# A change to a kernel

A Trainium2 kernel in raw Bass. Each change is traced through the code before it is run; then its result is given, and at the end why.

## The inputs

From the reference program:

~~~python
D_MODEL = 1024
BATCH = 1
SEQ = 1024
DEPTH = 1
GLA_HEADS = 4
GLA_DK = 64
GLA_DV = 128
GLA_LR = 16
GLA_GATE_TAU = 16.0
GLA_CHUNK = 64
S5_WIDTH = 512
S5_GROUP = 16
S5_GROUPS = S5_WIDTH // S5_GROUP
S5_STATE = 64
S5_DT_MIN = 0.001
S5_DT_MAX = 0.1
DIFF_HEADS = 4
DIFF_DH = 64
DIFF_DV = 2 * DIFF_DH
QBLOCK = 128
D_FF = 2816
CONV_W = 3
EPS = 1e-6
GLA_QK_COLS = GLA_HEADS * GLA_DK
GLA_V_COLS = GLA_HEADS * GLA_DV
DIFF_QK_COLS = DIFF_HEADS * 2 * DIFF_DH
DIFF_V_COLS = DIFF_HEADS * DIFF_DV
IN_SPLITS = (GLA_QK_COLS, GLA_QK_COLS, GLA_V_COLS, GLA_V_COLS, GLA_LR, S5_WIDTH,
             DIFF_QK_COLS, DIFF_QK_COLS, DIFF_V_COLS, 3 * D_MODEL)
IN_COLS = sum(IN_SPLITS)
kernel_name = 'hybrid_gla_s5_diffattn_block'
~~~

The reference program's inputs, by name, type and shape:

~~~text
x: float32 [1, 1024, 1024]
c: float32 [1, 1024]
ada_w: float32 [1, 1024, 6144]
ada_b: float32 [1, 6144]
norm1_g: float32 [1, 1024]
w_in: float32 [1, 1024, 6672]
gla_gk_w: float32 [1, 16, 256]
gla_gk_b: float32 [1, 256]
gla_norm_g: float32 [1, 128]
s5_lambda_re: float32 [1, 32, 64]
s5_lambda_im: float32 [1, 32, 64]
s5_b_re: float32 [1, 32, 64, 16]
s5_b_im: float32 [1, 32, 64, 16]
s5_c_re: float32 [1, 32, 16, 64]
s5_c_im: float32 [1, 32, 16, 64]
s5_d: float32 [1, 512]
s5_log_dt: float32 [1, 32]
s5_glu_w: float32 [1, 512, 512]
s5_glu_b: float32 [1, 512]
diff_q_norm_g: float32 [1, 64]
diff_k_norm_g: float32 [1, 64]
diff_lambda_q1: float32 [1, 64]
diff_lambda_k1: float32 [1, 64]
diff_lambda_q2: float32 [1, 64]
diff_lambda_k2: float32 [1, 64]
diff_subln_g: float32 [1, 128]
w_branch_gla: float32 [1, 512, 1024]
w_branch_s5: float32 [1, 512, 1024]
w_branch_diff: float32 [1, 512, 1024]
w_out: float32 [1, 1024, 1024]
norm2_g: float32 [1, 1024]
ffn_w_up: float32 [1, 1024, 5632]
ffn_conv_w: float32 [1, 3, 5632]
ffn_conv_b: float32 [1, 5632]
ffn_w_down: float32 [1, 2816, 1024]
~~~

## The kernel

This version passes the check below. Parts that the changes do not touch are left out, as marked.

~~~python
import math
import concourse.bass as bass
from concourse import mybir
from contextlib import ExitStack
F32 = mybir.dt.float32
F32R = mybir.dt.float32r
I32 = mybir.dt.int32
ALU = mybir.AluOpType
ACT = mybir.ActivationFunctionType
AX = mybir.AxisListType
P = 128
D = 1024
T = 1024
KD = D // P
HALF = 512
GLA_HEADS, GLA_DK, GLA_DV, GLA_LR, GLA_CHUNK = 4, 64, 128, 16, 64
GLA_PAIRS = GLA_HEADS // 2
NCH = T // GLA_CHUNK
S5W, S5G, S5H, S5P = 512, 32, 16, 64
S5T = S5W // P
PAIRS = S5G // 2
LC = 8
NC8 = T // LC
DH, DD = 4, 64
# ... lines 25 to 29 left out
EPS = 1e-6
# ... lines 31 to 35 left out
C_LR = C_GR + GLA_HEADS * GLA_DV
C_SU = C_LR + GLA_LR
C_DQ = C_SU + S5W
C_DK = C_DQ + DH * 2 * DD
C_DV = C_DK + DH * 2 * DD
C_GATE = C_DV + DH * 2 * DD
V_ADAB, V_N1, V_N2, V_C, V_GKB, V_S5D, V_GLUB, V_GLAG, V_SUBG, V_QG, V_KG, V_ROWS = (
    0, 48, 56, 64, 72, 74, 78, 82, 83, 84, 85, 86)
# ... lines 44 to 46 left out
V_END = V_CONVB + NT_FF
M_SH1, M_SC1, M_GT1, M_SH2, M_SC2, M_GT2 = 0, 8, 16, 24, 32, 40
class Chain:
    def __init__(self, eng, sem):
        self.eng, self.sem, self.n, self.extra, self.base, self.per = eng, sem, 0, 0, 0, 0
    def loop(self, reg, per):
        self.base, self.per, self.extra = self.n, per, reg * per
    def end(self, count):
        assert self.n - self.base == self.per, (self.n - self.base, self.per)
        self.n, self.extra = self.base + self.per * count, 0
# ... lines 57 to 63 left out
        self.n, self.reg, self.per, self.base = 0, None, 0, 0
    def loop(self, reg, per):
        assert per % 2 == 0 and self.n % 2 == 0
        self.base, self.reg, self.per = self.n, reg, per
    def end(self, count):
        assert self.n - self.base == self.per, (self.n - self.base, self.per)
        self.n, self.reg = self.base + self.per * count, None
    def next(self):
        self.n += 1
        return self.n - 1
# ... lines 74 to 77 left out
def build(nc, a, last_stage=99):
    w_in = a["w_in"][0]
    ctx = ExitStack()
    KB = 1024
    ctx.enter_context(nc.sbuf_tensor("slab", [P, 415 * 128], F32))
    BASE = 16512
    def at(name, shape, dt, off):
        return nc.alloc_sbuf_tensor_at(name, shape, dt, offset=BASE + off)
    small = [0]
    def const(name, shape, dt=F32):
# ... lines 88 to 93 left out
    ident = const("ident", [P, P])
# ... lines 95 to 97 left out
    cols = const("cols", [P, V_END])
    mod = const("mod", [P, 48])
    scale1 = const("scale1", [P, KD])
    scale2 = const("scale2", [P, KD])
    c_act = const("c_act", [P, KD])
    eps_col = const("eps_col", [P, 1])
# ... lines 104 to 122 left out
    H0, O0, M0, A0 = 32 * KB - 512, 96 * KB - 512, 128 * KB - 512, 160 * KB - 512
    h_hi = at("h_hi", [P, KD, T], F32R, H0)
    h_lo = at("h_lo", [P, KD, T], F32R, H0 + 32 * KB)
    o_hi = at("o_hi", [P, 4, T], F32R, O0)
    o_lo = at("o_lo", [P, 4, T], F32R, O0 + 16 * KB)
    M = at("M", [P, KD, T], F32, M0)
    rows_a = at("rows_a", [P, P], F32, H0)
    rows_b = at("rows_b", [P, P], F32, H0 + 512)
    R0 = at("R0", [P, T], F32, H0 + 8 * KB)
# ... lines 132 to 140 stand in the diff
    pY = ctx.enter_context(nc.psum_tensor("pY", [P, T], F32))
    acc = [pA, pB]
    def sem(name):
        return ctx.enter_context(nc.semaphore(name))
# ... lines 145 to 149 left out
    acc_free = [sem("acc_free0"), sem("acc_free1")]
    act_chain, dve_chain, pool_chain = sem("act_chain"), sem("dve_chain"), sem("pool_chain")
    settled = {e.engine: sem(f"settled_{n}") for n, e in
               (("sp", nc.sync), ("pool", nc.gpsimd), ("pe", nc.tensor), ("dve", nc.vector))}
    block = ctx.enter_context(nc.Block())
    S = {}
    total_units = [0]
    def s(name):
        if name not in S:
            S[name] = sem(name)
        return S[name]
    def settle(eng):
        eng.sem_inc(settled[eng.engine], 1)
    def ds_col(n):
# ... lines 164 to 170 stand in the diff
        else:
            u = units.n - 1
        t = tiles.next()
        if t >= 2:
            pe.wait_ge(acc_free[t % 2], tiles.half(t) - 1)
# ... lines 176 to 181 stand in the diff
                                           rp[:, k, hf * HALF:(hf + 1) * HALF],
                                           start=(n < 2), stop=(n >= total - 2))
                    if n == 0 and new_unit:
                        ins.then_inc(w_started, 1)
# ... lines 186 to 193 stand in the diff
            sp.wait_ge(w_split, units.whole(u) - 2)
            settle(sp)
        sp.dma_start(view(w_raw[:, u % 2]), src).then_inc(w_loaded[u % 2], 16)
    def load_cols(sp, units, w, col):
        load(sp, units, w[:, bass.ds(col, P)].rearrange("(k p) c -> p k c", p=P), lambda t: t)
    def load_k4(sp, units, w, col):
        load(sp, units, w[:, bass.ds(col, 256)].rearrange("(k p) c -> p k c", p=P),
             lambda t: t.rearrange("p (k c) n -> p k (c n)", k=4))
# ... lines 202 to 204 left out
    xT_dram = nc.dram_tensor("xT_scratch", (D, T), F32).ap()
# ... lines 206 to 208 left out
    rows_s = at("rows_s", [PAIRS, 3, P], F32, H0 + 2 * KB)
# ... lines 210 to 243 stand in the diff
    th, sn, sh, cm = [mk(f"ph_{i}", [P, PAIRS]) for i in range(4)]
# ... lines 245 to 256 stand in the diff
    g_lr = blk("g_lr", 0, [GLA_LR, T])
# ... lines 258 to 279 left out
    m_sig = blk("m_sig", 0, [P, 2, T])
    m_t = blk("m_t", 2, [P, T])
# ... lines 282 to 285 left out
    def _(sp):
        units = Count()
# ... lines 288 to 303 stand in the diff
                             a[nm][0].rearrange("(r g) p h -> g p r h", g=2)[gp]).then_inc(s("s5_b_in"), 16)
        for r, nm in enumerate(("s5_c_re", "s5_c_im")):
            cv = a[nm][0].rearrange("(t r g) h p -> t g r h p", g=2, t=2)
# ... lines 307 to 335 stand in the diff
                for j in (0, 2):
                    load_cols(sp, units, w_in, C_GATE + b * D + (i * 4 + j) * P)
                    load_cols(sp, units, w_in, C_GATE + b * D + (i * 4 + j + 1) * P)
# ... lines 339 to 345 stand in the diff
            with sp.Fori(0, GLA_PAIRS) as i:
                units.loop(i, 6)
# ... lines 348 to 441 left out
    def _(pe):
        units, tiles = Count(), Count()
        mm, tr = nc.tensor.matmul, nc.tensor.transpose
        s5_col = lambda q: HALF * (q % 2) + P * (q // 2)
# ... lines 446 to 467 left out
        mm(pA[:, 368:370], ones[0:DD, :], lam_pr[:], start=True, stop=True).then_inc(s("rows_T"), 1)
        for q in range(4):
            pe.wait_ge(s(f"x_in{q}"), 16)
        for k in range(KD):
            if k >= 2:
                pe.wait_ge(s("xT_copied"), k - 1)
            for tt in range(NQB):
                ins = tr([pX, pY][k % 2][:, tt * P:(tt + 1) * P], x_tok[:, tt, k * P:(k + 1) * P], ident[:])
# ... lines 476 to 481 stand in the diff
            for c in range(4):
                for k in range(KD):
# ... lines 484 to 498 stand in the diff
            if r:
# ... lines 500 to 504 left out
        pe.wait_ge(s("G_ready"), 1)
        for rnd in range(4):
            pe.wait_ge(s("PT_copied"), 4)
            if rnd >= 2:
                pe.wait_ge(s("K_copied"), rnd - 1)
            for q in range(8):
                gr = rnd * 8 + q
                pr, gp = gr // 2, gr % 2
                for r in range(2):
                    ins = mm([pX, pY][rnd % 2][0:S5H, s5_col(q):s5_col(q) + P], s_Bb[r][64 * gp:64 * gp + 64, pr, :],
# ... lines 515 to 520 stand in the diff
            for half in range(2):
                if r:
                    pe.wait_ge(s("V_copied"), half + 1)
                for pr in range(8 * half, 8 * half + 8):
                    for gp in range(2):
# ... lines 526 to 531 stand in the diff
        for rnd in range(4):
            if rnd >= 2:
                pe.wait_ge(s("Y_copied"), rnd - 1)
            for q in range(8):
                gr = rnd * 8 + q
                pr, gp = gr // 2, gr % 2
# ... lines 538 to 549 stand in the diff
                units.loop(i, 6)
                tiles.loop(i, 8)
                for j in (0, 2):
# ... lines 553 to 566 stand in the diff
                tiles.loop(i, 6)
# ... lines 568 to 703 left out
        if last_stage >= 6:
            pe.wait_ge(s("h_ready2"), KD)
            def down(q, g):
                pe.wait_ge(s("act_split"), g * 2 + 2)
                for n in range(2):
# ... lines 709 to 715 stand in the diff
                units.loop(i, 12)
                tiles.loop(i, 24)
# ... lines 718 to 734 left out
    def _(act):
        units, tiles = Count(), Count()
        act_ = nc.scalar.activation
        chain = Chain(act, act_chain)
        d, w = chain.did, chain.wait
        def full(t):
            act.wait_ge(acc_full[t % 2], tiles.half(t))
# ... lines 742 to 765 left out
        for q, nm in enumerate(("diff_lambda_q1", "diff_lambda_k1", "diff_lambda_q2", "diff_lambda_k2")):
# ... lines 767 to 774 stand in the diff
                if ready is not None:
                    ready(k)
# ... lines 777 to 788 stand in the diff
        act_(cols[:, V_CONV:V_CONV + P], pA[:, 128:256], ACT.Copy)
        act_(cols[:, V_CONV + P:V_END], pA[:, 256:304], ACT.Copy)
        act_(l_re[:], pA[:, 320:336], ACT.Copy)
        act_(l_im[:], pA[:, 336:352], ACT.Copy)
        act_(l_dt[:], pA[:, 352:368], ACT.Copy)
# ... lines 794 to 806 stand in the diff
        act_(sn[:], th[:], ACT.Sin)
        act_(sh[:], th[:], ACT.Sin, scale=0.5).then_inc(s("sines"), 1)
        for n in range(4):
# ... lines 810 to 830 stand in the diff
            w()
            act_(o_hi[:, t, :], s_Yp[:, t, :], ACT.Copy).then_inc(s("gelu_hi"), 1)
        for t in range(S5T):
            n = tiles.next()
            full(n)
            if t:
                act.wait_ge(s("glu_out"), t)
# ... lines 838 to 846 stand in the diff
                    for q in range(2):
                        n = tiles.next()
                        full(n)
# ... lines 850 to 857 stand in the diff
            act_(g_lr[:], acc[n % 2][0:GLA_LR, :], ACT.Copy).then_inc(acc_free[n % 2], 1)
            n = tiles.next()
            full(n)
            act_(junk[:], acc[n % 2][:, 0:2], ACT.Copy).then_inc(acc_free[n % 2], 1)
            with act.Fori(0, GLA_PAIRS) as i:
# ... lines 863 to 891 left out
                for hd in range(2):
                    if hd:
                        n = tiles.next()
                        full(n)
                        act_(g_sil[:], acc[n % 2][:], ACT.Silu).then_inc(acc_free[n % 2], 1)
                        act.wait_ge(s("gla_split"), i * 2 + 1)
                    act.wait_ge(s("g_o_full"), i * 2 + (hd + 1))
                    act_(g_sq[:], pY[:], ACT.Square).then_inc(s("g_sq_ready"), 1)
                    act.wait_ge(s("g_inv"), i * 2 + (hd + 1))
                    act_(g_rstd[:], g_rstd[:], ACT.Sqrt).then_inc(s("g_rstd_ready"), 1)
                    act.wait_ge(s("g_y_ready"), i * 2 + (hd + 1))
# ... lines 903 to 909 stand in the diff
                for hh in range(2):
                    for qk in range(2):
# ... lines 912 to 915 left out
                        act_(d_tmp[:, 0, :], acc[n % 2][:], ACT.Square).then_inc(s("d_sq_ready"), 1)
                        act.wait_ge(s("d_inv"), i * 4 + (2 * hh + qk + 1))
                        act_(d_rs[:], d_rs[:], ACT.Sqrt).then_inc(s("d_rstd_ready"), 1)
# ... lines 919 to 931 left out
                    for qb in range(NQB):
# ... lines 933 to 935 left out
                        act_(d_wT[:, 0:qb + 1, (qb % 4) * QB:(qb % 4 + 1) * QB],
                             pX[:, 0:(qb + 1) * QB].rearrange("p (a b) -> p a b", b=QB), ACT.Copy).then_inc(s("d_wT_copied"), 1)
                        if qb % 4 == 3:
# ... lines 939 to 941 left out
                            act_(o_sq[:], pY[:, 0:HALF], ACT.Square).then_inc(s("d_osq_ready"), 1)
                            act.wait_ge(s("d_oinv"), no)
                            act_(o_sq[:], pY[:, HALF:T], ACT.Sqrt).then_inc(s("d_orstd"), 1)
                            act.wait_ge(s("d_o_read"), no)
                            act_(o_hi[:, bass.ds(i * 2 + hh, 1), grp * HALF:(grp + 1) * HALF].rearrange("p a b -> p (a b)"),
# ... lines 947 to 953 stand in the diff
                act_(h_hi[:, k, :], M[:, k, :], ACT.Copy).then_inc(s("merged_hi"), 1)
            act.wait_ge(s("merged_split"), 1)
            act.dma_start(M[:], xT_dram.rearrange("(k p) t -> p k t", p=P)).then_inc(s("xT_in"), 16)
# ... lines 957 to 963 stand in the diff
                    for ag in range(2):
# ... lines 965 to 971 left out
                        act_(buf[:, c, :], acc[n % 2][:], ACT.Identity, scale=cols[:, bass.ds(ch, 1)],
                             bias=cols[:, bass.ds(chb, 1)]).then_inc(s("f_lin"), 1)
# ... lines 974 to 993 left out
    def _(dve):
        v = nc.vector
        tiles = Count()
        chain = Chain(dve, dve_chain)
        d, w = chain.did, chain.wait
        TT, TS, STT = v.tensor_tensor, v.tensor_scalar, v.scalar_tensor_tensor
        MUL, ADD, SUB = ALU.mult, ALU.add, ALU.subtract
        def one(ins):
            d(ins)
            w()
        def full(t):
            dve.wait_ge(acc_full[t % 2], tiles.half(t))
        def freed(t):
            dve.wait_ge(acc_free[t % 2], tiles.half(t))
# ... lines 1008 to 1010 left out
        v.tensor_copy(rows_s[:, 2, :].rearrange("p (g q) -> p g q", g=2),
                      dt_row[:].unsqueeze(2).to_broadcast([PAIRS, 2, S5P])).then_inc(s("dt_rows"), 1)
        dve.wait_ge(s("cols_ready"), 1)
# ... lines 1014 to 1044 stand in the diff
            one(TS(e_n[:], e_n[:], 12582912.0, None, SUB))
            one(STT(e_r[:], e_n[:], -0.693145751953125, e_x[:], MUL, ADD))
# ... lines 1047 to 1058 left out
        def cmul(oi, ar, ai, br, bi, tmp):
            d(TT(tmp[0], ar, br, MUL))
            d(TT(tmp[1], ai, bi, MUL))
            d(TT(tmp[2], ar, bi, MUL))
# ... lines 1063 to 1069 stand in the diff
        one(TS(sn[:], sn[:], 12582912.0, None, SUB))
        for c in (-6.28125, -0.0019340515136718750, -1.2556659146e-06):
            one(STT(th[:], sn[:], c, th[:], MUL, ADD))
        TS(th[:], th[:], -3.1415925, 3.1415925, ALU.max, ALU.min).then_inc(s("angle_ready"), 1)
# ... lines 1074 to 1086 left out
        one(v.tensor_copy(L[1][:, :, 1], ci[:]))
        def small_tmp(n):
# ... lines 1089 to 1095 stand in the diff
        one(TT(wv_re[:], l_im[:], l_im[:], MUL))
        one(TT(inv[:], inv[:], wv_re[:], ADD))
# ... lines 1098 to 1102 left out
        d(TT(wv_re[:], e_x[:], e_n[:], ADD))
        one(TT(wv_im[:], e_r[:], e_q[:], SUB))
# ... lines 1105 to 1110 stand in the diff
            for j in range(LC):
                d(v.tensor_copy(s_LR[r][:, :, j], L[r][:, :, LC - 1 - j]))
        w()
        HP = PAIRS // 2
        for hp in range(2):
            q = slice(hp * HP, hp * HP + HP)
            sh4 = [P, HP, LC, S5H]
            tmp = [s_tt[:, n, 0:1024].rearrange("p (a b c) -> p a b c", a=HP, b=LC) for n in range(4)]
            cmul([s_Ppre[r][:, q, :].rearrange("p a (b c) -> p a b c", b=LC) for r in range(2)],
                 s_Bb[0][:, q, :].unsqueeze(2).to_broadcast(sh4), s_Bb[1][:, q, :].unsqueeze(2).to_broadcast(sh4),
# ... lines 1121 to 1127 stand in the diff
            tmp = [s_tt[:, n, :].rearrange("p (a b c) -> p a b c", a=HP, b=9) for n in range(4)]
            ins4 = [(s_C[r][:, q, :].unsqueeze(2).to_broadcast(sh4)) for r in range(2)]
# ... lines 1130 to 1133 left out
            one(TT(tmp[3], ins4[1], lam4[0], MUL))
# ... lines 1135 to 1141 stand in the diff
        for sq in range(3):
            cmul([u_r[:], u_i[:]], u_r[:], u_i[:], u_r[:], u_i[:], [e_x[:], e_n[:], e_r[:], e_q[:]])
# ... lines 1144 to 1150 stand in the diff
            for c0 in range(0, n, step):
                tmp = [t[:, 0:PAIRS * step].rearrange("p (a b) -> p a b", b=step) for t in st]
# ... lines 1153 to 1156 left out
        for sign in (-1, 1):
            if sign == 1:
                for r in range(2):
                    for pr in range(PAIRS):
# ... lines 1161 to 1169 stand in the diff
                Er, Ei, Vr, Vi = s_E[0][:, q], s_E[1][:, q], s_V[0][:, q], s_V[1][:, q]
# ... lines 1171 to 1174 left out
                if sign == -1:
# ... lines 1176 to 1187 stand in the diff
        for t in range(S5T):
            STT(s_Yp[:, t, :], s_uP2[:, t, :], cols[:, V_S5D + t:V_S5D + t + 1], s_Yp[:, t, :], MUL, ADD).then_inc(s("yd_ready"), 1)
            if t:
                lo_gelu(t - 1)
        lo_gelu(S5T - 1)
# ... lines 1193 to 1205 stand in the diff
                    g0 = tiles.n
                    tiles.n += 2
                    for q in range(2):
                        n = tiles.next()
# ... lines 1210 to 1225 stand in the diff
                tiles.loop(i, 6)
                chain.loop(i, 17)
                v.tensor_copy(gkw_cur[:], gkw[:, bass.ds(i * P, P)]).then_inc(s("gkw_ready"), 1)
                dve.wait_ge(s("z_full"), i + 1)
                TS(g_kinv[:], pX[:], cols[:, bass.ds(V_GKB + i, 1)], None, ADD).then_inc(s("g_z"), 1)
# ... lines 1231 to 1260 left out
                for hd in range(2):
# ... lines 1262 to 1269 left out
                    v.reciprocal(g_rstd[:], g_rstd[:]).then_inc(s("g_inv"), 1)
                    dve.wait_ge(s("g_rstd_ready"), no)
                    STT(g_sq[:], pY[:], cols[:, V_GLAG:V_GLAG + 1], g_rstd[:], MUL, MUL).then_inc(s("g_o_read"), 1)
# ... lines 1273 to 1276 left out
                    TT(o_lo[:, slot, :].rearrange("p a b -> p (a b)"), g_sq[:],
# ... lines 1278 to 1284 stand in the diff
                tiles.loop(i, 38)
                chain.loop(i, 54)
                for hh in range(2):
                    one(TS(d_R[:], d_R[:], 0.25, None, MUL))
                    for qk in range(2):
# ... lines 1290 to 1292 left out
                        TS(d_rs[:], pX[:], 1.0 / DD, EPS, MUL, ADD).then_inc(s("d_var_read"), 1)
# ... lines 1294 to 1315 left out
                    for qb in range(NQB):
# ... lines 1317 to 1325 left out
                        if qb % 4 == 3:
# ... lines 1327 to 1330 left out
                            v.reciprocal(pY[:, HALF:T], pY[:, HALF:T]).then_inc(s("d_oinv"), 1)
                            dve.wait_ge(s("d_orstd"), no)
                            STT(o_sq[:], pY[:, 0:HALF], subg[:], o_sq[:], MUL, MUL).then_inc(s("d_o_read"), 1)
                            dve.wait_ge(s("d_hi"), no)
                            pos = (slice(None), bass.ds(i * 2 + hh, 1), slice(grp * HALF, (grp + 1) * HALF))
                            TT(o_lo[pos].rearrange("p a b -> p (a b)"), o_sq[:],
# ... lines 1337 to 1343 stand in the diff
                ins = TT(h_lo[:, k, :], M[:, k, :], h_hi[:, k, :].bitcast(F32), SUB)
            ins.then_inc(s("merged_split"), 1)
            dve.wait_ge(s("xT_in"), 16)
            with dve.Fori(0, 4) as i:
                tiles.loop(i, 2)
                for j in range(2):
                    n = tiles.next()
                    full(n)
# ... lines 1352 to 1358 stand in the diff
                for c in range(2):
# ... lines 1360 to 1408 left out
~~~

## The check

Each version is built for the chip and then run in the instruction-level simulator with its race detector on. The run must end, and the outputs must be finite and agree with the reference within bounds. A version can fail by a data race, a semaphore race, a deadlock, NaN or inf, wrong values, a read of memory that it has not written, or a refusal by the build. The simulator fills memory that was never written with NaN and refuses most reads of bytes that still belong to an earlier tile. The race detector takes semaphore waits and drains, with what follows from them, as order. Queue order serves between TensorE's matmuls and transposes, except in the row-tile case below; on another engine it does not order a compute instruction's write after an earlier compute instruction's read, whatever the distance. It also counts as data races, when nothing orders them, two engines on one PSUM bank and 32-partition quadrant, reads included; two matmuls from different row tiles of one tiling mode into one bank and quadrant; and two Pool instructions in which different Q7 cores both read or both write the same 16 partitions, the cores being counted from each operand's start partition. A wait on an engine's compute instruction covers its earlier compute instructions. Most reads of SBUF or PSUM bytes last written under another tensor's name are refused, padding included.

## Change 1, to the kernel above

~~~diff
--- before.py
+++ after.py
@@ -132,9 +132,9 @@
     rows_c = at("rows_c", [P, P], F32, H0 + KB)
     x_tok = at("x_tok", [P, NQB, D], F32, O0)
     ada_ring = at("ada_ring", [P, 2, KD, HALF], F32, M0)
-    xT0 = at("xT0", [P, KD, T], F32, A0)
-    n_tmp = at("n_tmp", [P, 2, T], F32, A0 + 32 * KB)
-    n_rstd = at("n_rstd", [P, T], F32, A0 + 40 * KB)
+    xT0 = at("xT0", [P, KD, T], F32, H0 + 32 * KB)
+    n_tmp = at("n_tmp", [P, 2, T], F32, A0 + 36 * KB)
+    n_rstd = at("n_rstd", [P, T], F32, O0 + 18 * KB)
     pA = ctx.enter_context(nc.psum_tensor("pA", [P, T], F32))
     pB = ctx.enter_context(nc.psum_tensor("pB", [P, T], F32))
     pX = ctx.enter_context(nc.psum_tensor("pX", [P, T], F32))
@@ -164,7 +164,7 @@
         return HALF * (n % 2) + P * (n % 8 // 2)
     def v3(t, n):
         return t.rearrange("p (a b) -> p a b", a=n)
-    def gemm(pe, units, tiles, new_unit, ks, lhs, rhs_hi, rhs_lo, extra=None):
+    def gemm(pe, units, tiles, new_unit, ks, rhs_hi, rhs_lo, ready=None):
         if new_unit:
             u = units.next()
             pe.wait_ge(w_split, units.whole(u))
@@ -176,6 +176,8 @@
         dst = acc[t % 2]
         n, total = 0, len(ks) * 6
         for k, w in ks:
+            if ready is not None:
+                pe.wait_ge(ready, k + 1)
             for wp, rp in ((w_hi, rhs_hi), (w_hi, rhs_lo), (w_lo, rhs_hi)):
                 for hf in range(2):
                     ins = nc.tensor.matmul(dst[:, hf * HALF:(hf + 1) * HALF], wp[:, u % 2, w, :],
@@ -186,8 +188,8 @@
                     n += 1
         ins.then_inc(acc_full[t % 2], 1)
     K8 = [(k, k) for k in range(8)]
-    def gemm_h(pe, units, tiles):
-        gemm(pe, units, tiles, True, K8, None, h_hi, h_lo)
+    def gemm_h(pe, units, tiles, ready=None):
+        gemm(pe, units, tiles, True, K8, h_hi, h_lo, ready)
     def load(sp, units, src, view):
         u = units.next()
         if u >= 2:
@@ -210,34 +212,26 @@
     dt_row = at("dt_row", [PAIRS, 2], F32, H0 + 4 * KB)
     s_G = [at(f"s_G{r}", [P, PAIRS, 9, S5H], F32, A0 + 9216 * r) for r in range(2)]
     s_U = at("s_U", [P, S5G, NC8], F32, A0 + 18 * KB)
-    s_uP = at("s_uP", [P, S5T, LC, NC8], F32, M0 + 16 * KB)
+    s_uP = at("s_uP", [P, S5T, LC, NC8], F32, A0 + 18 * KB)
     s_PT = [at(f"s_PT{r}", [P, PAIRS, P], F32, M0 + 8 * KB * r) for r in range(2)]
     s_Toep = at("s_Toep", [P, S5G, P], F32, M0 + 16 * KB)
     s_Ppre = [at(f"s_Ppre{r}", [P, PAIRS, P], F32, O0 + 8 * KB * r) for r in range(2)]
     s_K = at("s_K", [S5H, S5G, P], F32, O0)
     s_V = [at(f"s_V{r}", [P, PAIRS, NC8], F32, O0 + 8 * KB * r) for r in range(2)]
     s_E = [at(f"s_E{r}", [P, PAIRS, NC8], F32, O0 + 16 * KB + 8 * KB * r) for r in range(2)]
-    s_X = [at(f"s_X{r}", [P, PAIRS, NC8], F32, M0 + 8 * KB * r) for r in range(2)]
-    s_t = at("s_t", [P, 4 * 640], F32, A0 + 34 * KB)
+    s_t = at("s_t", [P, 4 * 512], F32, A0 + 36 * KB)
     s_Y = at("s_Y", [P, S5G, NC8], F32, O0)
     s_Yp = at("s_Yp", [P, S5T, T], F32, A0)
-    s_uP2 = at("s_uP2", [P, S5T, T], F32, M0)
-    s_sig = at("s_sig", [P, T], F32, A0 + 18 * KB)
-    s_res = at("s_res", [P, S5T, T], F32, M0 + 16 * KB)
-    s_big = at("s_big", [P, 2, T], F32, O0 + 16 * KB)
+    s_uP2 = at("s_uP2", [P, S5T, T], F32, A0 + 18 * KB)
+    s_sig = at("s_sig", [P, T], F32, A0 + 34 * KB)
     SM = A0 + 44 * KB
-    def small_s5():
-        off = [SM]
-        def mk(name, shape, dt=F32):
-            n = 4
-            for x in shape[1:]:
-                n *= x
-            t = at(name, shape, dt, off[0])
-            off[0] += (n + 31) // 32 * 32
-            assert off[0] <= A0 + 48 * KB + 1024 * 0 + 16 * KB * 0 + 0 or True
-            return t
-        return mk, off
-    mk, _off = small_s5()
+    small_end = [SM]
+    def mk(name, shape, dt=F32):
+        n = 4
+        for x in shape[1:]:
+            n *= x
+        small_end[0] += (n + 31) // 32 * 32
+        return at(name, shape, dt, small_end[0] - (n + 31) // 32 * 32)
     l_re, l_im, l_dt = mk("l_re", [P, PAIRS]), mk("l_im", [P, PAIRS]), mk("l_dt", [P, PAIRS])
     e_x, e_n, e_r, e_q, e_em, e_e = [mk(f"e_{i}", [P, PAIRS]) for i in range(6)]
     e_int = mk("e_int", [P, PAIRS], I32)
@@ -245,12 +239,12 @@
     cosv, cr, ci, inv = [mk(f"cc_{i}", [P, PAIRS]) for i in range(4)]
     wv_re, wv_im, mag8 = [mk(f"wv_{i}", [P, PAIRS]) for i in range(3)]
     Lp = [mk(f"Lp{r}", [P, PAIRS, 9]) for r in range(2)]
-    assert _off[0] <= A0 + 48 * KB, _off[0]
+    assert small_end[0] <= A0 + 48 * KB
     s_LR = [at(f"s_LR{r}", [P, PAIRS, 8], F32, O0 + 24 * KB + 512 * r) for r in range(2)]
-    s_B = [at(f"s_B{r}", [P, PAIRS, S5H], F32, O0 + 26 * KB + KB * r) for r in range(2)]
+    s_B = [at(f"s_B{r}", [P, PAIRS, S5H], F32, H0 + 5 * KB + KB * r) for r in range(2)]
     s_Bb = [at(f"s_Bb{r}", [P, PAIRS, S5H], F32, O0 + 28 * KB + KB * r) for r in range(2)]
     s_C = [at(f"s_C{r}", [P, PAIRS, S5H], F32, O0 + 30 * KB + KB * r) for r in range(2)]
-    c_rows = at("c_rows", [P, 2, 2, P], F32, O0 + 16 * KB)
+    c_rows = at("c_rows", [P, 2, 2, P], F32, H0 + 12 * KB)
     s_tt = at("s_tt", [P, 4, 2304 // 2], F32, A0 + 18 * KB)
     def blk(name, n, shape):
         return at(name, shape, F32, A0 + 4 * KB * n)
@@ -288,16 +282,6 @@
         x_v = a["x"][0].rearrange("(n p) d -> p n d", p=P)
         for q in range(4):
             sp.dma_start(x_tok[:, 2 * q:2 * q + 2, :], x_v[:, 2 * q:2 * q + 2, :]).then_inc(s(f"x_in{q}"), 16)
-        ada_v = a["ada_w"][0].rearrange("(k p) c -> p k c", p=P)
-        for n in range(12):
-            if n >= 2:
-                sp.wait_ge(s("ada_used"), n - 1)
-            sp.dma_start(ada_ring[:, n % 2], ada_v[:, :, n * HALF:(n + 1) * HALF]).then_inc(s(f"ada_in{n % 2}"), 16)
-            if n == 2:
-                sp.wait_ge(s("xT_copied"), KD)
-                sp.dma_start(xT_dram.rearrange("(k p) t -> p k t", p=P), xT0[:]).then_inc(s("xT_stored"), 16)
-        for t in range(2):
-            load_cols(sp, units, w_in, C_SU + t * P)
         for r, nm in enumerate(("s5_b_re", "s5_b_im")):
             for gp in range(2):
                 sp.dma_start(s_B[r][64 * gp:64 * gp + 64],
@@ -307,29 +291,40 @@
             for t in range(2):
                 for gp in range(2):
                     sp.dma_start(c_rows[:, r, t, 64 * gp:64 * gp + 64], cv[t, gp]).then_inc(s("s5_c_in"), 16)
-        for t in range(2, 4):
+        ada_v = a["ada_w"][0].rearrange("(k p) c -> p k c", p=P)
+        for n in range(12):
+            if n >= 2:
+                sp.wait_ge(s("ada_used"), n - 1)
+            sp.dma_start(ada_ring[:, n % 2], ada_v[:, :, n * HALF:(n + 1) * HALF]).then_inc(s(f"ada_in{n % 2}"), 16)
+            if n == 2:
+                sp.wait_ge(s("xT_copied"), KD)
+                sp.dma_start(xT_dram.rearrange("(k p) t -> p k t", p=P), xT0[:]).then_inc(s("xT_stored"), 16)
+        for t in range(S5T):
             load_cols(sp, units, w_in, C_SU + t * P)
+        sp.wait_ge(s("K_copied"), 4)
+        sp.wait_ge(s("Toep_zero"), 1)
+        for j in range(LC):
+            sp.dma_start(s_Toep[16 * j:16 * j + 16, :, 16 * j:P], s_K[:, :, 0:P - 16 * j]).then_inc(s("Toep_in"), 16)
         for t in range(S5T):
             sp.wait_ge(acc_free[t % 2], t // 2 + 1)
             sp.dma_start(u_dram[t * P:(t + 1) * P, :], s_uP[:, t]).then_inc(s("u_out"), 16)
         sp.wait_ge(s("u_out"), 16 * S5T)
-        sp.wait_ge(s("G_ready"), 1)
         u_v = u_dram.rearrange("(g h) (j c) -> j h g c", h=S5H, j=LC)
         for j in range(LC):
             sp.dma_start(s_U[16 * j:16 * j + 16], u_v[j]).then_inc(s("U_in"), 16)
-        sp.wait_ge(s("K_copied"), 4)
-        sp.wait_ge(s("Toep_zero"), 1)
-        for j in range(LC):
-            sp.dma_start(s_Toep[16 * j:16 * j + 16, :, 16 * j:P], s_K[:, :, 0:P - 16 * j]).then_inc(s("Toep_in"), 16)
-        load_k4(sp, units, a["s5_glu_w"][0], 0)
-        load_k4(sp, units, a["s5_glu_w"][0], 256)
+        for g in range(6):
+            load_cols(sp, units, w_in, C_GATE + D + g * P)
         y_v = y_dram.rearrange("(g h) (j c) -> j h g c", h=S5H, j=LC)
         sp.wait_ge(s("Y_copied"), 4)
         for j in range(LC):
             sp.dma_start(y_v[j], s_Y[16 * j:16 * j + 16]).then_inc(s("y_out"), 16)
+        for g in range(6, KD):
+            load_cols(sp, units, w_in, C_GATE + D + g * P)
         sp.dma_start(s_uP2[:], u_dram.rearrange("(t p) n -> p t n", p=P)).then_inc(s("uP_in"), 16)
         sp.wait_ge(s("y_out"), 16 * LC)
         sp.dma_start(s_Yp[:], y_dram.rearrange("(t p) n -> p t n", p=P)).then_inc(s("Yp_in"), 16)
+        load_k4(sp, units, a["s5_glu_w"][0], 0)
+        load_k4(sp, units, a["s5_glu_w"][0], 256)
         def merge_loads(b, w):
             with sp.Fori(0, 2) as i:
                 units.loop(i, 6)
@@ -339,7 +334,11 @@
                     load_k4(sp, units, w, (i * 4 + j) * P)
             units.end(2)
         if last_stage >= 2:
-            merge_loads(1, a["w_branch_s5"][0])
+            with sp.Fori(0, 2) as i:
+                units.loop(i, 2)
+                for j in (0, 2):
+                    load_k4(sp, units, a["w_branch_s5"][0], (i * 4 + j) * P)
+            units.end(2)
         if last_stage >= 3:
             load_cols(sp, units, w_in, C_LR)
             load_cols(sp, units, w_in, C_LR)
@@ -476,6 +475,11 @@
             ins.then_inc(s("xT_full"), 1)
         pe.wait_ge(s("xT_copied"), KD)
         norm_sums(1)
+        pe.wait_ge(s("s5_c_in"), 16 * 8)
+        for r in range(2):
+            for t in range(2):
+                ins = tr(pX[:, (2 * r + t) * P:(2 * r + t + 1) * P], c_rows[:, r, t, :], ident[:])
+        ins.then_inc(s("C_T"), 1)
         pe.wait_ge(s("c_ready"), 1)
         for n in range(12):
             pe.wait_ge(s(f"ada_in{n % 2}"), 16 * (n // 2 + 1))
@@ -484,15 +488,6 @@
                     ins = mm(pA[:, 512 + 4 * n + c:513 + 4 * n + c], ada_ring[:, n % 2, k, c * P:(c + 1) * P],
                              c_act[:, k:k + 1], start=(k == 0), stop=(k == KD - 1))
             ins.then_inc(s("ada_used"), 1)
-        pe.wait_ge(s("mod_ready"), 1)
-        pe.wait_ge(s("h_ready1"), KD)
-        for t in range(S5T):
-            gemm_h(pe, units, tiles)
-        pe.wait_ge(s("s5_c_in"), 16 * 8)
-        for r in range(2):
-            for t in range(2):
-                ins = tr(pX[:, (2 * r + t) * P:(2 * r + t + 1) * P], c_rows[:, r, t, :], ident[:])
-        ins.then_inc(s("C_T"), 1)
         for r in range(2):
             pe.wait_ge(s("Ppre_ready"), 1)
             pe.wait_ge(s("C_copied"), 1)
@@ -515,6 +510,11 @@
                              s_G[r][64 * gp:64 * gp + 64, pr, 0:8, :].rearrange("p a b -> p (a b)"),
                              start=(r == 0), stop=(r == 1))
             ins.then_inc(s("K_full"), 1)
+        pe.wait_ge(s("mod_ready"), 1)
+        for t in range(S5T):
+            gemm_h(pe, units, tiles, s("h_ready1") if t == 0 else None)
+        for g in range(2):
+            gemm_h(pe, units, tiles)
         pe.wait_ge(s("U_in"), 16 * LC)
         pe.wait_ge(s("K_copied"), 4)
         for r in range(2):
@@ -526,6 +526,8 @@
                         ins = mm([pX, pY][half][64 * gp:64 * gp + 64, (pr % 8) * P:(pr % 8 + 1) * P],
                                  s_PT[r][:, pr, 64 * gp:64 * gp + 64], s_U[:, 2 * pr + gp, :], start=True, stop=True)
                 ins.then_inc(s("V_full"), 1)
+        for g in range(2, 6):
+            gemm_h(pe, units, tiles)
         pe.wait_ge(s("X_ready"), 1)
         pe.wait_ge(s("Toep_in"), 16 * LC)
         pe.wait_ge(s("V_copied"), 4)
@@ -538,12 +540,15 @@
                 dst = [pX, pY][rnd % 2][:, s5_col(q):s5_col(q) + P]
                 mm(dst, s_Toep[:, gr, :], s_U[:, gr, :], start=True, stop=False)
                 for r in range(2):
-                    ins = mm(dst, s_G[r][64 * gp:64 * gp + 64, pr, 1:9, :].rearrange("p a b -> p (a b)"),
-                             s_X[r][64 * gp:64 * gp + 64, pr, :], start=False, stop=(r == 1))
+                    ins = mm([pX, pY][rnd % 2][:, s5_col(q) + 1:s5_col(q) + P],
+                             s_G[r][64 * gp:64 * gp + 64, pr, 1:9, :].rearrange("p a b -> p (a b)"),
+                             s_V[r][64 * gp:64 * gp + 64, pr, 0:NC8 - 1], start=False, stop=(r == 1))
             ins.then_inc(s("Y_full"), 1)
+        for g in range(6, KD):
+            gemm_h(pe, units, tiles)
         pe.wait_ge(s("gelu_split"), S5T)
         for t in range(4):
-            gemm(pe, units, tiles, t % 2 == 0, [(k, 2 * k + t % 2) for k in range(4)], None, o_hi, o_lo)
+            gemm(pe, units, tiles, t % 2 == 0, [(k, 2 * k + t % 2) for k in range(4)], o_hi, o_lo)
         def merge(b, ready, count):
             pe.wait_ge(s(ready), count)
             with pe.Fori(0, 2) as i:
@@ -553,14 +558,21 @@
                     gemm_h(pe, units, tiles)
                     gemm_h(pe, units, tiles)
                     for c in range(2):
-                        gemm(pe, units, tiles, c == 0, [(k, 2 * k + c) for k in range(4)], None, o_hi, o_lo)
+                        gemm(pe, units, tiles, c == 0, [(k, 2 * k + c) for k in range(4)], o_hi, o_lo)
             units.end(2)
             tiles.end(2)
         if last_stage >= 2:
-            merge(1, "s5_split", S5T)
+            pe.wait_ge(s("s5_split"), S5T)
+            with pe.Fori(0, 2) as i:
+                units.loop(i, 2)
+                tiles.loop(i, 4)
+                for j in range(4):
+                    gemm(pe, units, tiles, j % 2 == 0, [(k, 2 * k + j % 2) for k in range(4)], o_hi, o_lo)
+            units.end(2)
+            tiles.end(2)
         if last_stage >= 3:
             gemm_h(pe, units, tiles)
-            gemm(pe, units, tiles, True, [(0, 0)], None, h_hi, h_lo)
+            gemm(pe, units, tiles, True, [(0, 0)], h_hi, h_lo)
             pe.wait_ge(acc_free[0], tiles.half(tiles.n - 2))
             with pe.Fori(0, GLA_PAIRS) as i:
                 units.loop(i, 6)
@@ -709,7 +721,7 @@
                     for m in range(4):
                         gemm_down(pe, units, tiles, m, q)
             def gemm_down(pe, units, tiles, m, q):
-                gemm(pe, units, tiles, m == 0, [(2 * q + k, 4 * k + m) for k in range(2)], None, o_hi, o_lo)
+                gemm(pe, units, tiles, m == 0, [(2 * q + k, 4 * k + m) for k in range(2)], o_hi, o_lo)
             for t in range(4):
                 gemm_h(pe, units, tiles)
             with pe.Fori(0, (FG - 1) // 2) as i:
@@ -767,8 +779,6 @@
             row_in(lam_in[:, q:q + 1], a[nm][0].rearrange("(p o) -> p o", o=1))
         for k in range(KD):
             act.wait_ge(s("xT_full"), k + 1)
-            if k >= 2:
-                act.wait_ge(s("sq_summed1"), k - 1) if False else None
             act_(xT0[:, k, :], [pX, pY][k % 2][:], ACT.Copy).then_inc(s("xT_copied"), 1)
         def norm_squares(tag, X, ready):
             for k in range(KD):
@@ -777,12 +787,14 @@
                 if k >= 2:
                     act.wait_ge(s(f"sq_summed{tag}"), k - 1)
                 act_(n_tmp[:, k % 2, :], X[:, k, :], ACT.Square).then_inc(s(f"sq_ready{tag}"), 1)
-        def norm_rest(tag):
-            act.wait_ge(s(f"nrm_inv{tag}"), 1)
-            act_(n_rstd[:], n_rstd[:], ACT.Sqrt).then_inc(s(f"nrm_rstd{tag}"), 1)
-            for k in range(KD):
-                act.wait_ge(s(f"nrm_t{tag}"), k + 1)
-                act_(h_hi[:, k, :], n_tmp[:, k % 2, :], ACT.Copy).then_inc(s(f"nrm_hi{tag}"), 1)
+        def norm_rstd(tag):
+            act.wait_ge(s(f"sq_summed{tag}"), KD)
+            d(act_(n_rstd[:], pY[:], ACT.Ln, scale=1.0 / D, bias=eps_col[:]))
+            w()
+            act_(n_rstd[:], n_rstd[:], ACT.Exp, scale=-0.5).then_inc(s(f"nrm_rstd{tag}"), 1)
+        def norm_hi(tag, k):
+            act.wait_ge(s(f"nrm_t{tag}"), k + 1)
+            act_(h_hi[:, k, :], n_tmp[:, k % 2, :], ACT.Copy).then_inc(s(f"nrm_hi{tag}"), 1)
         norm_squares(1, xT0, lambda k: act.wait_ge(s("xT_copied"), k + 1))
         act.wait_ge(s("rows_T"), 1)
         act_(cols[:, 0:V_ROWS], pA[:, 0:V_ROWS], ACT.Copy)
@@ -794,13 +806,9 @@
         act_(lam_e[:], pA[:, 368:370], ACT.Exp).then_inc(s("cols_ready"), 1)
         act.wait_ge(s("cols_ready"), 1)
         act_(c_act[:], cols[:, V_C:V_C + KD], ACT.Silu).then_inc(s("c_ready"), 1)
-        act.wait_ge(s("R_stored"), 16)
-        norm_rest(1)
-        for t in range(S5T):
-            n = tiles.next()
-            full(n)
-            act_(s_uP[:, t], acc[n % 2].rearrange("p (c j) -> p j c", j=LC), ACT.Copy).then_inc(acc_free[n % 2], 1)
+        norm_rstd(1)
         act.wait_ge(s("C_T"), 1)
+        act.wait_ge(s("xT_full"), KD)
         act_(s_C[0].rearrange("p a b -> p (a b)"), pX[:, 0:256], ACT.Copy)
         act_(s_C[1].rearrange("p a b -> p (a b)"), pX[:, 256:512], ACT.Copy).then_inc(s("C_copied"), 1)
         act.wait_ge(s("angle_ready"), 1)
@@ -810,21 +818,37 @@
             act.wait_ge(s("PT_full"), n + 1)
             act_(s_PT[n // 2][:, 8 * (n % 2):8 * (n % 2) + 8, :].rearrange("p a b -> p (a b)"), [pX, pY][n % 2][:],
                  ACT.Copy).then_inc(s("PT_copied"), 1)
+        act.wait_ge(s("R_stored"), 16)
         for n in range(4):
+            norm_hi(1, 2 * n)
+            norm_hi(1, 2 * n + 1)
             act.wait_ge(s("K_full"), n + 1)
             act_(s_K[:, 8 * n:8 * n + 8, :].rearrange("p (r g) b -> p g r b", g=2),
                  [pX, pY][n % 2][0:S5H, :].rearrange("p (g r b) -> p g r b", g=2, b=P),
                  ACT.Copy).then_inc(s("K_copied"), 1)
+        act.wait_ge(s("G_ready"), 1)
+        for t in range(S5T):
+            n = tiles.next()
+            full(n)
+            act_(s_uP[:, t], acc[n % 2].rearrange("p (c j) -> p j c", j=LC), ACT.Copy).then_inc(acc_free[n % 2], 1)
+        def gate(g):
+            n = tiles.next()
+            full(n)
+            act_(M[:, g, :], acc[n % 2][:], ACT.Sigmoid).then_inc(acc_free[n % 2], 1)
         act.wait_ge(s("Toep_in"), 16 * LC)
         for n in range(4):
             act.wait_ge(s("V_full"), n + 1)
             act_(s_V[n // 2][:, 8 * (n % 2):8 * (n % 2) + 8, :].rearrange("p a b -> p (a b)"), [pX, pY][n % 2][:],
                  ACT.Copy).then_inc(s("V_copied"), 1)
+        for g in range(4):
+            gate(g)
         for n in range(4):
             act.wait_ge(s("Y_full"), n + 1)
             act_(s_Y[:, 8 * n:8 * n + 8, :].rearrange("p (r g) b -> p g r b", g=2),
                  [pX, pY][n % 2][:].rearrange("p (g r b) -> p g r b", g=2, b=P),
                  ACT.Copy).then_inc(s("Y_copied"), 1)
+        for g in range(4, KD):
+            gate(g)
         for t in range(S5T):
             act.wait_ge(s("yd_ready"), t + 1)
             d(act_(s_Yp[:, t, :], s_Yp[:, t, :], ACT.Gelu_apprx_tanh))
@@ -838,9 +862,9 @@
             act_(s_sig[:], acc[n % 2][:], ACT.Sigmoid, bias=cols[:, V_GLUB + t:V_GLUB + t + 1]).then_inc(acc_free[n % 2], 1)
         for t in range(S5T):
             act.wait_ge(s("glu_out"), S5T)
-            act_(o_hi[:, t, :].rearrange("p (c j) -> p j c", j=LC), s_res[:, t, :].rearrange("p (j c) -> p j c", j=LC),
+            act_(o_hi[:, t, :].rearrange("p (c j) -> p j c", j=LC), s_Yp[:, t, :].rearrange("p (j c) -> p j c", j=LC),
                  ACT.Copy).then_inc(s("s5_hi"), 1)
-        def merge(first):
+        def merge():
             with act.Fori(0, 2) as i:
                 tiles.loop(i, 8)
                 for j in (0, 2):
@@ -850,8 +874,7 @@
                         act_(m_sig[:, q, :], acc[n % 2][:], ACT.Sigmoid).then_inc(acc_free[n % 2], 1)
                     tiles.n += 2
             tiles.end(2)
-        if last_stage >= 2:
-            merge(True)
+        tiles.n += KD
         if last_stage >= 3:
             n = tiles.next()
             full(n)
@@ -903,7 +926,7 @@
                     act_(o_hi[:, bass.ds(i * 2 + hd, 1), :].rearrange("p a b -> p (a b)"), g_sq[:], ACT.Copy).then_inc(s("g_hi"), 1)
             tiles.end(GLA_PAIRS)
             chain.end(GLA_PAIRS)
-            merge(False)
+            merge()
         if last_stage >= 4:
             with act.Fori(0, DH // 2) as i:
                 tiles.loop(i, 38)
@@ -947,7 +970,7 @@
                                  o_sq[:], ACT.Copy).then_inc(s("d_hi"), 1)
                     tiles.n += 16
             tiles.end(DH // 2)
-            merge(False)
+            merge()
         if last_stage >= 5:
             for k in range(KD):
                 act.wait_ge(s("merged_add"), 2 * KD)
@@ -957,7 +980,9 @@
             first = tiles.n
             tiles.n += 8
             norm_squares(2, M, lambda k: act.wait_ge(acc_free[(first + k) % 2], tiles.half(first + k)))
-            norm_rest(2)
+            norm_rstd(2)
+            for k in range(KD):
+                norm_hi(2, k)
         if last_stage >= 6:
             def up(g, par, start):
                 for c in range(2):
@@ -1014,31 +1039,23 @@
         one(STT(neg_lam[:], lam_e[:, 1:2], LAMBDA_INIT, lam_e[:, 0:1], SUB, SUB))
         d(TS(subg[:], cols[:, V_SUBG:V_SUBG + 1], 1.0 - LAMBDA_INIT, None, MUL))
         d(TS(qg[:], cols[:, V_QG:V_QG + 1], DD ** -0.5, None, MUL))
-        def norm_head(tag):
-            dve.wait_ge(s(f"sq_summed{tag}"), KD)
-            one(TS(n_rstd[:], pY[:], 1.0 / D, EPS, MUL, ADD))
-            v.reciprocal(n_rstd[:], n_rstd[:]).then_inc(s(f"nrm_inv{tag}"), 1)
         def norm_rest(tag, X, scale, shift):
-            dve.wait_ge(s(f"nrm_rstd{tag}"), 1)
             def lo(k):
                 dve.wait_ge(s(f"nrm_hi{tag}"), k + 1)
                 TT(h_lo[:, k, :], n_tmp[:, k % 2, :], h_hi[:, k, :].bitcast(F32), SUB).then_inc(s(f"h_ready{tag}"), 1)
             for k in range(KD):
                 if k >= 2:
                     dve.wait_ge(s(f"h_ready{tag}"), k - 1)
-                one(TT(n_tmp[:, k % 2, :], X[:, k, :], n_rstd[:], MUL))
-                TS(n_tmp[:, k % 2, :], n_tmp[:, k % 2, :], scale[:, k:k + 1], mod[:, shift + k:shift + k + 1],
-                   MUL, ADD).then_inc(s(f"nrm_t{tag}"), 1)
+                if X is None:
+                    TS(n_tmp[:, k % 2, :], xT0[:, k, :], scale[:, k:k + 1], mod[:, shift + k:shift + k + 1],
+                       MUL, ADD).then_inc(s(f"nrm_t{tag}"), 1)
+                else:
+                    one(TT(n_tmp[:, k % 2, :], X[:, k, :], n_rstd[:], MUL))
+                    TS(n_tmp[:, k % 2, :], n_tmp[:, k % 2, :], scale[:, k:k + 1], mod[:, shift + k:shift + k + 1],
+                       MUL, ADD).then_inc(s(f"nrm_t{tag}"), 1)
                 if k:
                     lo(k - 1)
             lo(KD - 1)
-        norm_head(1)
-        dve.wait_ge(s("ada_used"), 12)
-        one(TT(mod[:], pA[:, 512:560], cols[:, V_ADAB:V_ADAB + 48], ADD))
-        d(STT(scale1[:], mod[:, M_SC1:M_SC1 + 8], 1.0, cols[:, V_N1:V_N1 + 8], ADD, MUL))
-        STT(scale2[:], mod[:, M_SC2:M_SC2 + 8], 1.0, cols[:, V_N2:V_N2 + 8], ADD, MUL).then_inc(s("mod_ready"), 1)
-        dve.wait_ge(s("mod_ready"), 1)
-        norm_rest(1, xT0, scale1, M_SH1)
         def expm1(out_m1, out_e, x):
             one(TS(e_x[:], x, -87.3, 88.7, ALU.max, ALU.min))
             one(TS(e_n[:], e_x[:], 1.0 / math.log(2.0), 12582912.0, MUL, ADD))
@@ -1063,7 +1080,6 @@
             one(TT(tmp[3], ai, br, MUL))
             d(TT(oi[0], tmp[0], tmp[1], SUB))
             one(TT(oi[1], tmp[2], tmp[3], ADD))
-        one(TS(l_re[:], l_re[:], 1.0, None, MUL))
         expm1(e_em[:], l_dt[:], l_dt[:])
         one(TT(th[:], l_im[:], l_dt[:], MUL))
         one(TS(sn[:], th[:], 1.0 / (2 * math.pi), 12582912.0, MUL, ADD))
@@ -1089,7 +1105,7 @@
             return [s_tt[:, q, 0:PAIRS * n].rearrange("p (a b) -> p a b", b=n) for q in range(4)]
         def wide(t, n):
             return t.to_broadcast([P, PAIRS, n])
-        for lo_, n in ((1, 1), (1, 2), (1, 4)):
+        for n in (1, 2, 4):
             cmul([L[r][:, :, n + 1:2 * n + 1] for r in range(2)], L[0][:, :, 1:n + 1], L[1][:, :, 1:n + 1],
                  wide(L[0][:, :, n:n + 1], n), wide(L[1][:, :, n:n + 1], n), small_tmp(n))
         one(TT(inv[:], l_re[:], l_re[:], MUL))
@@ -1105,6 +1121,7 @@
         d(TT(wv_re[:], wv_re[:], inv[:], MUL))
         one(TT(wv_im[:], wv_im[:], inv[:], MUL))
         dve.wait_ge(s("s5_b_in"), 16 * 4)
+        dve.wait_ge(s("xT_full"), KD)
         cmul([s_Bb[0][:], s_Bb[1][:]], s_B[0][:], s_B[1][:], wv_re[:].unsqueeze(2).to_broadcast([P, PAIRS, S5H]),
              wv_im[:].unsqueeze(2).to_broadcast([P, PAIRS, S5H]), small_tmp(S5H))
         for r in range(2):
@@ -1121,7 +1138,6 @@
                  s_LR[0][:, q, :].unsqueeze(3).to_broadcast(sh4), s_LR[1][:, q, :].unsqueeze(3).to_broadcast(sh4), tmp)
         v.memset(junk[:], 0.0).then_inc(s("Ppre_ready"), 1)
         dve.wait_ge(s("C_copied"), 1)
-        dve.wait_ge(s("xT_stored"), 16)
         for hp in range(2):
             q = slice(hp * HP, hp * HP + HP)
             sh4 = [P, HP, 9, S5H]
@@ -1135,7 +1151,18 @@
             d(TT(s_G[0][:, q], tmp[0], tmp[1], SUB))
             one(STT(s_G[1][:, q].rearrange("p a b c -> p (a b c)"), s_tt[:, 2, :], -1.0, s_tt[:, 3, :], MUL, SUB))
         v.memset(junk[:], 0.0).then_inc(s("G_ready"), 1)
-        dve.wait_ge(s("u_out"), 16 * S5T)
+        dve.wait_ge(s("xT_stored"), 16)
+        dve.wait_ge(s("nrm_rstd1"), 1)
+        for k in range(KD):
+            ins = TT(xT0[:, k, :], xT0[:, k, :], n_rstd[:], MUL)
+        d(ins)
+        w()
+        dve.wait_ge(s("ada_used"), 12)
+        one(TT(mod[:], pA[:, 512:560], cols[:, V_ADAB:V_ADAB + 48], ADD))
+        d(STT(scale1[:], mod[:, M_SC1:M_SC1 + 8], 1.0, cols[:, V_N1:V_N1 + 8], ADD, MUL))
+        STT(scale2[:], mod[:, M_SC2:M_SC2 + 8], 1.0, cols[:, V_N2:V_N2 + 8], ADD, MUL).then_inc(s("mod_ready"), 1)
+        dve.wait_ge(s("mod_ready"), 1)
+        norm_rest(1, None, scale1, M_SH1)
         v.memset(s_Toep[:], 0.0).then_inc(s("Toep_zero"), 1)
         dve.wait_ge(s("K_copied"), 4)
         u_r, u_i = cosv, sn
@@ -1144,7 +1171,7 @@
             one(TT(e_e[:], e_e[:], e_e[:], MUL))
         d(v.tensor_copy(s_E[0][:, :, 0], u_r[:]))
         one(v.tensor_copy(s_E[1][:, :, 0], u_i[:]))
-        st = [s_t[:, 640 * q:640 * q + 640] for q in range(4)]
+        st = [s_t[:, 512 * q:512 * q + 512] for q in range(4)]
         for e in range(7):
             n = 1 << e
             step = min(n, 32)
@@ -1161,9 +1188,6 @@
                         d(v.tensor_tensor_scan(s_V[r][:, pr, :], e_e[:, pr:pr + 1].to_broadcast([P, NC8]), s_V[r][:, pr, :],
                                                0.0, MUL, ADD))
                 w()
-                dve.wait_ge(s("V_full"), 4)
-                for r in range(2):
-                    d(v.memset(s_X[r][:, :, 0], 0.0))
             for q4 in range(4):
                 q = slice(4 * q4, 4 * q4 + 4)
                 tmp = [t[:, 0:512].rearrange("p (a b) -> p a b", b=NC8) for t in st]
@@ -1176,12 +1200,12 @@
                     d(TT(Vr, tmp[0], tmp[1], ADD))
                     one(TT(Vi, tmp[2], tmp[3], SUB))
                 else:
-                    d(TT(s_X[0][:, q, 1:NC8], tmp[0][:, :, 0:NC8 - 1], tmp[1][:, :, 0:NC8 - 1], SUB))
-                    one(TT(s_X[1][:, q, 1:NC8], tmp[2][:, :, 0:NC8 - 1], tmp[3][:, :, 0:NC8 - 1], ADD))
+                    d(TT(Vr, tmp[0], tmp[1], SUB))
+                    one(TT(Vi, tmp[2], tmp[3], ADD))
         v.memset(junk[:], 0.0).then_inc(s("X_ready"), 1)
         dve.wait_ge(s("uP_in"), 16)
         dve.wait_ge(s("Yp_in"), 16)
-        tiles.n += S5T
+        tiles.n += S5T + KD
         def lo_gelu(t):
             dve.wait_ge(s("gelu_hi"), t + 1)
             TT(o_lo[:, t, :], s_Yp[:, t, :], o_hi[:, t, :].bitcast(F32), SUB).then_inc(s("gelu_split"), 1)
@@ -1193,13 +1217,13 @@
         for t in range(S5T):
             n = tiles.next()
             freed(n)
-            TT(s_res[:, t, :], s_Yp[:, t, :], s_sig[:], MUL).then_inc(s("glu_out"), 1)
+            TT(s_Yp[:, t, :], s_Yp[:, t, :], s_sig[:], MUL).then_inc(s("glu_out"), 1)
         for t in range(S5T):
             dve.wait_ge(s("s5_hi"), t + 1)
             vw = lambda x: x.rearrange("p (c j) -> p j c", j=LC)
-            TT(vw(o_lo[:, t, :]), s_res[:, t, :].rearrange("p (j c) -> p j c", j=LC), vw(o_hi[:, t, :].bitcast(F32)),
+            TT(vw(o_lo[:, t, :]), s_Yp[:, t, :].rearrange("p (j c) -> p j c", j=LC), vw(o_hi[:, t, :].bitcast(F32)),
                SUB).then_inc(s("s5_split"), 1)
-        def merge(first, base=0):
+        def merge(base):
             with dve.Fori(0, 2) as i:
                 tiles.loop(i, 8)
                 for j in (0, 2):
@@ -1210,16 +1234,20 @@
                         freed(g0 + q)
                         full(n)
                         m_out = M[:, bass.ds(i * 4 + (j + q), 1), :].rearrange("p a b -> p (a b)")
-                        if first:
-                            TT(m_out, acc[n % 2][:], m_sig[:, q, :], MUL).then_inc(acc_free[n % 2], 1)
-                        else:
-                            TT(m_t[:], acc[n % 2][:], m_sig[:, q, :], MUL).then_inc(acc_free[n % 2], 1)
-                            freed(n)
-                            TT(m_out, m_out, m_t[:], ADD).then_inc(s("merged_add"), 1)
-                            dve.wait_ge(s("merged_add"), i * 4 + (base + j + q + 1))
+                        TT(m_t[:], acc[n % 2][:], m_sig[:, q, :], MUL).then_inc(acc_free[n % 2], 1)
+                        freed(n)
+                        TT(m_out, m_out, m_t[:], ADD).then_inc(s("merged_add"), 1)
+                        dve.wait_ge(s("merged_add"), i * 4 + (base + j + q + 1))
             tiles.end(2)
         if last_stage >= 2:
-            merge(True)
+            with dve.Fori(0, 2) as i:
+                tiles.loop(i, 4)
+                for j in range(4):
+                    n = tiles.next()
+                    full(n)
+                    m_out = M[:, bass.ds(i * 4 + j, 1), :].rearrange("p a b -> p (a b)")
+                    TT(m_out, acc[n % 2][:], m_out, MUL).then_inc(acc_free[n % 2], 1)
+            tiles.end(2)
         if last_stage >= 3:
             tiles.n += 2
             with dve.Fori(0, GLA_PAIRS) as i:
@@ -1278,7 +1306,7 @@
                        o_hi[:, slot, :].rearrange("p a b -> p (a b)").bitcast(F32), SUB).then_inc(s("gla_split"), 1)
             tiles.end(GLA_PAIRS)
             chain.end(GLA_PAIRS)
-            merge(False)
+            merge(0)
         if last_stage >= 4:
             dve.wait_ge(s("R_in"), 16)
             with dve.Fori(0, DH // 2) as i:
@@ -1337,7 +1365,7 @@
                                o_hi[pos].rearrange("p a b -> p (a b)").bitcast(F32), SUB).then_inc(s("diff_split"), 1)
             tiles.end(DH // 2)
             chain.end(DH // 2)
-            merge(False, KD)
+            merge(KD)
         if last_stage >= 5:
             for k in range(KD):
                 dve.wait_ge(s("merged_hi"), k + 1)
@@ -1352,7 +1380,7 @@
                     mk_ = M[:, bass.ds(i * 2 + j, 1), :].rearrange("p a b -> p (a b)")
                     STT(mk_, acc[n % 2][:], mod[:, bass.ds(M_GT1 + j + i * 2, 1)], mk_, MUL, ADD).then_inc(acc_free[n % 2], 1)
             tiles.end(4)
-            norm_head(2)
+            dve.wait_ge(s("nrm_rstd2"), 1)
             norm_rest(2, M, scale2, M_SH2)
         if last_stage >= 6:
             def up(g, par):
~~~

### Trace

1. The hunks, in order.
- xT0 goes to H0+32 KB (the bytes of h_lo), n_tmp to A0+36 KB, n_rstd to O0+18 KB.
- gemm loses an unused argument and gains `ready`.
- s_uP and s_uP2 go to A0+18 KB, s_sig to A0+34 KB; s_t shrinks to 4*512; s_X, s_res and s_big go; s_B moves to H0+5 KB, c_rows to H0+12 KB.
- SP: s_B and c_rows loads come early; Toep_in is issued before u_out; eight gate loads are added.
- PE: C_T comes before the ada loop, u tiles after K; gates surround V and Y; Y reads s_V instead of s_X; the S5 merge has only its four branch tiles per trip.
- ACT: rstd through Ln and Exp, norm_hi among the K copies, gates into M.
- DVE: in-place normalisation of xT0, in-place s_V, s_Yp for s_res, M multiplied by its gate in place.

2. xT0 over h_lo. The shapes match, so h_lo[k] covers xT0[k]. Does `lo(k)` overwrite a slice still to be read? TS k reads xT0[k] and raises nrm_t1; ACT then writes h_hi[k] and raises nrm_hi1; `lo(k)` waits nrm_hi1 >= k+1. The DRAM store is covered by `dve.wait_ge(s("xT_stored"), 16)`, ACT's squares by nrm_rstd1. The eight TTs end in `d(ins)` and `w()`, and a wait on the last covers the earlier ones.

3. n_rstd at O0+18 KB lies in x_tok (O0 to O0+32 KB). ACT writes it after sq_summed1 = 8, and the PE transposes precede those sums on the TensorE queue. s_E covers it later, after K_copied = 4 and chained DVE instructions. In stage 5 it lies in o_lo, last read by PE in the merge before the projection. The eps_col write is in lines left out; nothing is concluded from it.

4. The H0 scratch. norm_hi k=1 writes H0+4..8 KB (s_B) and k=3 writes H0+12..16 KB (c_rows). nrm_t1 comes after G_ready on DVE, hence after the s_B reads and their chain waits; c_rows was read before C_T, which ACT waited for. pX for C_T: PE already has `pe.wait_ge(s("xT_copied"), KD)`. pY, read by norm_rstd, is rewritten by PT only behind C_copied, a later ACT instruction.

5. A0+18 KB. s_tt runs to A0+36 KB; s_uP and s_U both take A0+18..34 KB. ACT writes s_uP behind `act.wait_ge(s("G_ready"), 1)`; SP waits u_out = 64 before writing s_U; s_uP2 is loaded after Y_copied = 4, when PE has finished with s_U. n_tmp and s_t share A0+36..44 KB: the chained e_e and u_r instructions after the last `lo(7)` order the first s_t write.

6. Counts. Units on SP: 4 u + 8 gates + 2 GLU = 14, then 2 trips of 2 = 18; before 6 + 12 = 18. Tiles: 4+8+4+8 = 24 on PE; ACT 12+4 and `tiles.n += KD`, 24; DVE 12+4+8 = 24. All loops start even.

7. Could the new order deadlock? ACT's norm_hi(1,0) needs nrm_t1, which needs G_ready, ada_used = 12 and nrm_rstd1; none of these needs a K copy. K round 2 needs K_copied 1, which follows norm_hi 0 and 1. SP waits K_copied 4 after only four loads. Gates 0 and 1 stay in pA and pB during V; gate 2 needs acc_free from ACT's gate(0), which needs V_full 4, already issued. Gates 4 and 5 stay there during Y; gates 6 and 7 follow it. No cycle appears in the printed lines.

8. M as gate store. Gates 0 to 3 write M0..16 KB (s_PT) after V_full 4; gates 4 to 7 write M0+16..32 KB (s_Toep) after Y_full 4. DVE reads M after the GLU tiles' acc_free, later on ACT. These are ordered.

9. The shifted Y matmul: 127 columns from s_V[..., 0:127] into columns 1..127 of each 128 block. Column 0 keeps the Toeplitz term, which equals a zero state. Per bank the groups run one after the other, and gp = q%2 picks the bank, so row tiles 0 and 64 do not share one. The arithmetic is right.

10. Who else owns s_V's bytes while PE reads them? s_V[0] is O0..8 KB, s_V[1] O0+8..16 KB. The line `s_Y = at("s_Y", [P, S5G, NC8], F32, O0)` is unchanged: 32*128*4 = 16 KB, O0..16 KB. Formerly PE read s_X at M0 here and s_V was dead; now both are live.

11. Rounds by hand. Round 0: gr 0..7, pairs 0..3, reading s_V[0] at O0..2 KB; then Y_full = 1. ACT, past its gates, waits Y_full >= 1 and writes s_Y[:, 0:8, :], O0..4 KB, which is s_V[0] pairs 0..7. Round 1: gr 8..15, pairs 4..7, reading s_V[0] at O0+2..4 KB. Is round 1 ordered before that write, or after it? PE waits Y_copied only under `if rnd >= 2`, and ACT waits only for Y_full 1, which round 0 raises. Neither holds: a read on TensorE and a write on ScalarE of O0+2..4 KB are unordered.

12. Later rounds. Round 2 (pairs 8..11, O0+4..6 KB) waits Y_copied 1, while ACT's copy 1 writes O0+4..8 KB after Y_full 2: unordered again. Round 3 reads s_V[0] at O0+6..8 KB after Y_copied 2, so it certainly finds s_Y data under the name s_V; that is a refused read or wrong values, but comes later.

13. In-place s_Yp in the GLU: DVE's write waits acc_free of a GLU tile, and PE had waited gelu_split 4 first, so lo_gelu's reads are covered. ACT's o_hi copy waits glu_out 4, and s5_split gates the merge.

14. Weighing. The unordered pair in Y round 1 exists on every schedule and precedes the certain stale read in round 3. The forecast is a data race between ACT's s_Y copy and PE's reads of s_V in O0..16 KB. Engines run independently and are ordered only by semaphores, as the Trainium skill's architecture page states, and no semaphore joins these two.

Verdict before the run: it fails with a data race (chance of passing: 4 in 100).

### Result

The version failed with a data race.

~~~text
RaceCondition: Single-core race (core 0)
WRITE(s_Y_109) without proper synchronization with prior op READ(s_V0_104) which is PE instruction #1141, but this WRITE is only synchronized with PE instructions through #1139.
Prior Instruction I-2109 :  PE Matmult out=[dt.float32@pY_set+1:[[1024, 128], [1, 127]]] in=[dt.float32@s_V0_104_set+512:[[2048, 64], [1, 127]], dt.float32@s_G0_94_set+592:[[2304, 64], [1, 128]]] start_tensor_calc=False stop_tensor_calc=False tile_size=(64, 128) tile_position=(0, 0) 
Current Instruction I-5706 : ACT Activation wait:S[Y_full]>=1 out=[dt.float32@s_Y_109_set:[[4096, 128], [128, 2], [256, 4], [1, 128]]] in=[dt.float32@pX_set:[[1024, 128], [1, 1024]], 0, 1, 0] func=ActivationFunctionType.Copy  update:S[Y_copied]++1
~~~

## Trying a fix

Steps 10 and 11 found this. I-5706 is ACT's s_Y copy after Y_full>=1; I-2109, PE #1141, is round 1's s_V0 read at element 512, pair 4, O0+2 KB, beyond the covered #1139. s_Y needs 16 KB no longer read: O0+16 KB, where s_E is dead once X_ready is raised.

~~~diff
--- before.py
+++ after.py
@@ -221,5 +221,5 @@
     s_E = [at(f"s_E{r}", [P, PAIRS, NC8], F32, O0 + 16 * KB + 8 * KB * r) for r in range(2)]
     s_t = at("s_t", [P, 4 * 512], F32, A0 + 36 * KB)
-    s_Y = at("s_Y", [P, S5G, NC8], F32, O0)
+    s_Y = at("s_Y", [P, S5G, NC8], F32, O0 + 16 * KB)
     s_Yp = at("s_Yp", [P, S5T, T], F32, A0)
     s_uP2 = at("s_uP2", [P, S5T, T], F32, A0 + 18 * KB)
~~~

s_Y then fills O0+16..32 KB, clear of s_V. ACT's first copy follows Y_full 1, before which PE waited X_ready, so DVE's s_E reads are over. The next writers, o_hi over s_V and o_lo over s_Y, come after Yp_in, hence after y_out and Y_full 4. No count changes. The risk is a second fault hidden by the first, likely in the relocated scratch or the left-out lines. Chance of passing: 80 in 100.

The patched version passed the check.

The run confirms that the build and the whole check pass with s_Y at `O0 + 16 * KB`; the patched version was not run on a chip. The patch cures the fault: s_V and s_Y no longer share bytes, and no wait is added. It gives up nothing of the change, and each Y round may still overlap the copy before it. The change's other hunks were not tested one by one.

## Why change 1 failed

The rule is that a write needs a semaphore path from every earlier read of its bytes by another engine. It comes from the Trainium skill's architecture page, which states that engines run in parallel and synchronise only through semaphores. Before change 1 the Y rounds read s_X at M0, so s_V was dead when s_Y was written over it.

A chip would be harmed (not run). By the code, round 3 waits for Y_copied 2, when O0+4..8 KB already holds s_Y, and then reads s_V[0] at O0+6..8 KB.

The trace in hindsight. Steps 10 to 12 decided it, and they hold. Recounted: a round's four pairs take 2 KB of s_V[0], while a copy writes 4 KB of s_Y, so the copies run ahead of the reads. Units of 18 (SP, PE) and tiles of 24 (PE, ACT, DVE) agree wherever the counts are printed.

Step 1 understates one detail: gemm loses two unused arguments, `lhs` and `extra`. Step 3 leaves eps_col open because its lines are left out.

Step 12's second race and the overwritten read in round 3 follow from the code, though the message does not reach them. The patched version has neither. Its pass also bears out, for the simulator, the moves taken together in steps 2 to 9 and 13.

To carry over. When a change makes a loop read a buffer that used to be dead by then, list every name at those bytes that is written from then on, during the loop or after it, and check that each such write is ordered after the last read that still needs the old bytes.
